# A change to a kernel

A Trainium2 kernel in raw Bass. Each change is traced through the code before it is run; then its result is given, and at the end why.

## The inputs

From the reference program:

~~~python
D_MODEL = 1024
BATCH = 1
SEQ = 256
DEPTH = 1
DEC_BATCH = 8
DEC_SEQ = 8
PAST_LEN = 2048
PAGE_SIZE = 128
MIX_WIDTH = D_MODEL
RET_WIDTH = MIX_WIDTH // 2
RET_HEADS = 4
RET_HEAD_DIM = RET_WIDTH // RET_HEADS
MLSTM_WIDTH = MIX_WIDTH - RET_WIDTH
MLSTM_HEADS = 4
MLSTM_HEAD_DIM = MLSTM_WIDTH // MLSTM_HEADS
CONV_WIDTH = 4
CHUNK = 128
ROPE_BASE = 10000.0
N_EXPERTS = 32
TOP_K = 4
D_FF = D_MODEL
SWIGLU_LIMIT = 7.0
SWIGLU_ALPHA = 1.702
EXPERT_BLOCK = 128
N_MOD = 6
EPS = 1e-6
PROJ_SIZES = (RET_WIDTH, RET_WIDTH, RET_WIDTH, RET_WIDTH, 2 * MLSTM_WIDTH, MLSTM_WIDTH, MLSTM_WIDTH, MLSTM_HEADS, MLSTM_HEADS)
PROJ_COLS = sum(PROJ_SIZES)
kernel_name = 'hybrid_retention_mlstm_moe_step'
_drawn_inputs = setup_inputs
def setup_inputs(seed: int = 0) -> dict:
    key = jax.random.key(seed)
    ks = iter(jax.random.split(key, 32))
    f32 = jnp.float32
    def nrm(shape, scale):
        return jax.random.normal(next(ks), shape, f32) * scale
    return {
        'x_prompt': nrm((BATCH, SEQ, D_MODEL), 1.0),
        'x_sample': nrm((DEC_BATCH, DEC_SEQ, D_MODEL), 1.0),
        'c_prompt': nrm((BATCH, D_MODEL), 1.0),
        'c_sample': nrm((DEC_BATCH, D_MODEL), 1.0),
        'state_ret': nrm((DEPTH, DEC_BATCH, RET_HEADS, RET_HEAD_DIM, RET_HEAD_DIM), 0.5),
        'state_mlstm_c': nrm((DEPTH, DEC_BATCH, MLSTM_HEADS, MLSTM_HEAD_DIM, MLSTM_HEAD_DIM), 0.5),
        'state_mlstm_n': nrm((DEPTH, DEC_BATCH, MLSTM_HEADS, MLSTM_HEAD_DIM), 0.5),
        'state_mlstm_m': nrm((DEPTH, DEC_BATCH, MLSTM_HEADS), 1.0),
        'state_conv': nrm((DEPTH, DEC_BATCH, CONV_WIDTH - 1, 2 * MLSTM_WIDTH), 1.0),
        'w_mod': nrm((DEPTH, D_MODEL, N_MOD * D_MODEL), 0.5 * D_MODEL ** -0.5),
        'b_mod': nrm((DEPTH, N_MOD * D_MODEL), 0.02),
        'g_mix': 1.0 + nrm((DEPTH, D_MODEL), 0.02),
        'g_ffn': 1.0 + nrm((DEPTH, D_MODEL), 0.02),
        'w_in': nrm((DEPTH, D_MODEL, PROJ_COLS), D_MODEL ** -0.5),
        'b_igate': nrm((DEPTH, MLSTM_HEADS), 0.1),
        'b_fgate': jnp.linspace(3.0, 6.0, MLSTM_HEADS, dtype=f32)[None, :] + nrm((DEPTH, MLSTM_HEADS), 0.1),
        'w_conv': nrm((DEPTH, CONV_WIDTH, 2 * MLSTM_WIDTH), CONV_WIDTH ** -0.5),
        'b_conv': nrm((DEPTH, 2 * MLSTM_WIDTH), 0.02),
        'g_ret': 1.0 + nrm((DEPTH, RET_HEADS, RET_HEAD_DIM), 0.02),
        'g_mlstm': 1.0 + nrm((DEPTH, MLSTM_HEADS, MLSTM_HEAD_DIM), 0.02),
        'w_out': nrm((DEPTH, MIX_WIDTH, D_MODEL), MIX_WIDTH ** -0.5),
        'w_router': nrm((DEPTH, D_MODEL, N_EXPERTS), D_MODEL ** -0.5),
        'b_router': nrm((DEPTH, N_EXPERTS), 0.01),
        'w_up': nrm((DEPTH, N_EXPERTS, D_MODEL, 2 * D_FF), D_MODEL ** -0.5),
        'b_up': nrm((DEPTH, N_EXPERTS, 2 * D_FF), 0.02),
        'w_down': nrm((DEPTH, N_EXPERTS, D_FF, D_MODEL), D_FF ** -0.5),
        'b_down': nrm((DEPTH, N_EXPERTS, D_MODEL), 0.02),
        'g_final': 1.0 + nrm((D_MODEL,), 0.02),
    }
def setup_inputs(seed=0):
    import zlib
    import numpy as np
    out = dict(_drawn_inputs(seed))
    spreads = {}
    factors = {'g_ffn': 3.414,
     'g_ret': 7.69,
     'g_mlstm': 8.0,
     'b_router': 5.831,
     'b_up': 8.0,
     'b_down': 33.583,
     'g_final': 9.349}
    for name, (base, spread) in spreads.items():
        noise = np.random.default_rng([zlib.crc32(name.encode()), seed]).standard_normal(out[name].shape)
        drawn = base * np.exp(spread * noise) if base else spread * noise
        out[name] = __import__('jax').numpy.asarray(drawn.astype(out[name].dtype))
    for name, factor in factors.items():
        out[name] = (out[name] * factor).astype(out[name].dtype)
    return out
~~~

## The kernel

This version passes the check below. Parts that the changes do not touch are left out, as marked.

~~~python
import numpy as np
import concourse.bass as bass
from concourse import mybir
from contextlib import ExitStack
D = 1024
KD = D // 128
SEQ, NSEQ, TS = 256, 8, 8
NTOK = SEQ + NSEQ * TS
NT = 3
ROWS = [128, 128, 64]
H = 4
HD = 128
NE = 32
# ... lines 14 to 16 left out
PAST = 2048
BIG_BLOCK = 128
SIZES = (32, 64, 128)
ROUNDS = -(-NTOK // BIG_BLOCK)
SLOT = 4096
def log_gamma():
    return np.log1p(-np.exp2(-5.0 - np.arange(H, dtype=np.float32))).astype(np.float32)
def constant_tables():
# ... lines 25 to 43 left out
    pos = np.stack([i, i + 128, PAST + i % TS], 1).astype(f)
# ... lines 45 to 47 left out
    t["sin"] = np.sin(ang).astype(f).reshape(128, NT * 64)
    idx = np.stack([i, i, i % TS], 1).astype(f)
    length = np.array([128, 128, TS], f)
# ... lines 51 to 57 stand in the diff
def gate_selectors():
    s = np.zeros((128, 4, NTOK), np.float32)
    cond = np.concatenate([np.zeros(SEQ, int), 1 + np.arange(NSEQ * TS) // TS])
# ... lines 61 to 63 left out
def build(nc, a):
    F32, BF, I32, U32 = mybir.dt.float32, mybir.dt.bfloat16, mybir.dt.int32, mybir.dt.uint32
    ALU, ACT, AX = mybir.AluOpType, mybir.ActivationFunctionType, mybir.AxisListType
    X = AX.X
    tabs = constant_tables()
# ... lines 69 to 75 stand in the diff
            n = int(np.prod(shape))
            assert off + n <= WORDS, (off, shape)
            v = mem[:, off:off + n]
            if len(shape) == 1:
                return v
            names = "abcd"[:len(shape)]
            return v.rearrange(f"p ({' '.join(names)}) -> p {' '.join(names)}",
                               **{k: s for k, s in zip(names, shape)})
        def at_bf(off, *shape):
            n = int(np.prod(shape))
            v = mem[:, off:off + n // 2].bitcast(BF)
            if len(shape) == 1:
                return v
            names = "abcd"[:len(shape)]
            return v.rearrange(f"p ({' '.join(names)}) -> p {' '.join(names)}",
                               **{k: s for k, s in zip(names, shape)})
# ... lines 92 to 94 left out
        def take(n):
            o = cursor[0]
            cursor[0] += n
            assert cursor[0] <= WORDS, cursor[0]
            return o
# ... lines 100 to 103 left out
        CW = cursor[0] - C0
        def K(name, *shape):
            v = tabs[name]
            return at(const_off[name], *(shape or (v.shape[1],)))
        ident = K("ident")
        ones = K("ones")
        cT = at(take(KD * 32), KD, 32)
        parT = at(take(KD * 32), KD, 32)
        coefA = at(take(KD * 9), KD, 9)
        coefF = at(take(KD * 9), KD, 9)
        stat = at(take(160), 160)
        gt = {k: at(take(NT * H), NT, H) for k in
              ("ipre", "fpre", "fabs", "b", "g", "M", "mt", "mprev", "wint", "expm", "wk", "btot", "mlast")}
        igf = at(take(16), 16)
        m0all = at(take(32), NSEQ, H)
        m0tok = at(take(4), 4)
        cdec = at(take(64), 2, 32)
        nT = at(take(64), 2, 32)
        wg = at(take(KD * 8), KD, 8)
# ... lines 123 to 129 stand in the diff
        take(33)
        hr = at(take(4), 4)
        mv2 = at(take(8), H, 2)
        top8 = at(take(24), NT, 8)
        idx8 = mem[:, cursor[0]:cursor[0] + 24].bitcast(U32).rearrange("p (t k) -> p t k", t=NT)
        take(24)
        idxf = at(take(24), NT, 8)
        nmax = at(take(4), 4)
        logit = at(take(96), NT, 32)
        pexp = at(take(96), NT, 32)
        ss = at(take(8), 8)
        halves = at(take(4), 4)
        rs = at(take(8), 8)
        B0 = cursor[0]
        o = B0
        hT = at(o, KD, NTOK)
        comb = at(o + 1024, H, HD + 1)
        nrm = at(o + 1540, H, 128)
        xg = at(o, KD, 128)
        Pg = at(o + 1024, NT, 128); G = at(o + 1408, NTOK); P = at_bf(o + 1728, NT, 128)
# ... lines 150 to 156 stand in the diff
        acc = yfin; gateA = yfin; o += 3072
        mo = at(o, NT, 512); rg = at(o + 1536, NT, 512); xin = at(o, NT, D)
        h2p = at_bf(o, 3, NT, D); o += 3072
        rq = at(o, NT, 512); crow = at(o, D); o += 1536
        gateF = at(o, NT, D)
        gnorm = at(o, 2, 512)
        xpp = at(o, KD, 3 + SEQ); xps = at(o + KD * (3 + SEQ), KD, NSEQ, 3 + TS)
        o += KD * (3 + SEQ) + KD * NSEQ * (3 + TS)
# ... lines 165 to 177 stand in the diff
        assert o <= WORDS, o
        o = 4 * SLOT
        S0_near = at(o, 2, NSEQ, HD + 1); bmod = at(o, 12, 128); o += 2 * NSEQ * (HD + 1)
# ... lines 181 to 190 left out
        brows = at(4 * SLOT, 3 * D)
# ... lines 192 to 196 left out
        EARLY = 3
        SPLIT = [(0, 0), (1, 0), (0, 1), (2, 0), (1, 1), (0, 2), (2, 1), (1, 2), (2, 2)]
# ... lines 199 to 203 left out
        def S(name):
            if name not in sems:
                sems[name] = ctx.enter_context(nc.semaphore(name))
            return sems[name]
# ... lines 208 to 220 left out
        def flat(bank0, n):
            return psum[:, bank0:bank0 + -(-n // 512), :].rearrange("p b n -> p (b n)")[:, 0:n]
        def chained(eng, name):
            n = [0]
            def step(ins):
                n[0] += 1
                ins.then_inc(S(name), 1)
                eng.wait_ge(S(name), n[0])
# ... lines 229 to 263 left out
        def tok(t):
            return slice(128 * t, 128 * t + ROWS[t])
        block = ctx.enter_context(nc.Block())
        @block.sync
        def _(sp):
# ... lines 269 to 281 left out
            def load_state(i):
                src = a["state_mlstm_c"] if i >= H else a["state_ret"]
# ... lines 284 to 292 left out
            def expert_chunk(e, c):
                if c < 4:
                    src = a["w_up"][0][e, 256 * c:256 * (c + 1), :].rearrange("(j p) n -> p j n", p=128)
                    dst = at(c * SLOT, 2, 2 * D)
                else:
                    src = a["w_down"][0][e, 512 * (c - 4):512 * (c - 3), :].rearrange("(j p) n -> p j n", p=128)
                    dst = at(c * SLOT, 4, D)
# ... lines 300 to 327 left out
        def _(pe):
# ... lines 329 to 331 left out
            def take_chunk(n):
                pe.wait_ge(loaded[n % 4], 16 * (n // 4 + 1))
                return slot8(n % 4)
# ... lines 335 to 355 left out
            def cumulate():
                pe.wait_ge(S("logf_ready"), 1)
                for t in range(NT):
                    n = ROWS[t]
                    tri = K("tri") if t < 2 else K("triS")
# ... lines 361 to 396 left out
            for n in range(4, 20):
# ... lines 398 to 468 left out
                if name == "rv":
                    for h in range(2 * H):
                        src = (rq, rk)[h // H]
# ... lines 472 to 485 left out
            def scores(g):
                kind, t = GROUPS[g]
                n = ROWS[t]
                src = qkT if kind else rT
# ... lines 490 to 496 left out
            for g, (kind, t) in enumerate(GROUPS):
                n = ROWS[t]
                w = HD + kind
                src = qkT if kind else rT
# ... lines 501 to 553 left out
            pe.transpose(psum[0:4, 0, 128:256], Cst[:, 1, :, HD], ident).then_inc(S("n_rows"), 1)
            def turn_mixed(k, i):
                y = (rg, mo)[k // H]
                if i >= 6:
                    pe.wait_ge(S("evac2"), i - 5)
                for t in range(NT):
                    last = pe.transpose(psum[:, i % 6, tok(t)], y[0:ROWS[t], t, 128 * (k % H):128 * (k % H) + 128],
                                        ident[0:ROWS[t], 0:ROWS[t]])
# ... lines 562 to 573 stand in the diff
            pe.wait_ge(S("y_ready"), 5)
            pe.wait_ge(S("combined"), 6)
# ... lines 576 to 579 left out
            gate_rows(EARLY, 4)
            pe.wait_ge(S("y_ready"), 6)
# ... lines 582 to 642 stand in the diff
                    for k in range(KD):
                        for part in range(3):
# ... lines 645 to 734 left out
                        pe.wait_ge(S("added"), 3 * its + 2)
                    scatter(its, t)
            for part in range(3):
                pe.wait_ge(S(f"part{part}"), NT)
            gather(0, None)
            with pe.Fori(0, NE) as e:
                count = pe.value_load(counts_i[0:1, bass.ds(e, 1)], min_val=0, max_val=NTOK)
                count_next = pe.value_load(counts_i[0:1, bass.ds(e + 1, 1)], min_val=0, max_val=NTOK)
                expert(0, e, e, count, count_next)
            most = pe.value_load(counts_i[0:1, NE:NE + 1], min_val=0, max_val=NTOK)
# ... lines 745 to 753 left out
        def _(act):
            for dst, src in ((prow[0:4, :], a["w_conv"][0]), (prow[4:5, :], a["b_conv"]),
                             (prow[5:6, :], a["g_mix"]), (prow[6:7, :], a["g_ffn"]),
                             (prow[7:31, :], a["state_conv"][0].rearrange("b j n -> (b j) n"))):
                act.dma_start(dst, src).then_inc(S("params_in"), 16)
# ... lines 759 to 763 left out
            def evac(name, pairs):
# ... lines 765 to 767 left out
                act.copy(*pairs[-1]).then_inc(S("evacuated"), 1)
# ... lines 769 to 772 left out
            for t in range(4):
                src = a["b_mod"][0].rearrange("(n t j) -> t n j", t=4, j=128)[t]
                act.dma_start(bmod[32 * t:32 * t + 32, :, :], src.partition_broadcast(32)).then_inc(S("bmod_in"), 16)
            act.dma_start(wg[:, :, :], a["w_in"][0][:, 4096:4104].rearrange("(k p) n -> p k n", p=128)).then_inc(S("small_in"), 16)
            act.dma_start(igf[:, 0:4], a["b_igate"][0].partition_broadcast(128)).then_inc(S("small_in"), 16)
            act.dma_start(igf[:, 4:8], a["b_fgate"][0].partition_broadcast(128)).then_inc(S("small_in"), 16)
            act.dma_start(wr[:, :, :], a["w_router"][0].rearrange("(k p) n -> p k n", p=128)).then_inc(S("small_in"), 16)
# ... lines 780 to 785 left out
            def evac_modT(n):
                src = psum[:, bq(f"modT{n}"), 0:128].rearrange("p (t c) -> p t c", t=4)[:, :, 0:9]
# ... lines 788 to 819 left out
            for n in range(4, 20):
# ... lines 821 to 829 left out
                else:
                    for t in range(NT):
                        b = bq(f"{name}_{t}")
                        if name == "mv":
                            def dst(n_, c0, c1):
                                return vaug[0:n_, t, c0 // 128:c1 // 128, 0:128]
                        else:
                            def dst(n_, c0, c1):
                                return DST[name][0:n_, t, c0:c1]
                        if t < 2:
                            src = psum[:, b, :]
                            if name == "mv":
                                src = src.rearrange("p (h e) -> p h e", h=4)
                            evac(f"{name}_{t}", [(dst(128, 0, 512), src)])
                        else:
                            pairs = []
                            for u in range(2):
                                src = psum[64 * u:64 * u + 64, b, 0:256]
                                if name == "mv":
                                    src = src.rearrange("p (h e) -> p h e", h=2)
# ... lines 850 to 892 left out
            act.dma_start(a["m_s"][0], gt["mt"][TS - 1:64:TS, 2, :]).then_inc(S("state_out"), 16)
# ... lines 894 to 897 left out
            for i in range(2 * H):
                act.wait_ge(S("carriedS"), i + 1)
                dst = a["c_s"] if i >= H else a["ret_s"]
# ... lines 901 to 904 left out
            act.copy(tmpB[0:4, 1, :], psum[0:4, 0, 128:256]).then_inc(S("n_copied"), 1)
# ... lines 906 to 910 left out
            act.dma_start(sel.rearrange("p u t -> p (u t)"), a["selectors"]).then_inc(S("sel_in"), 16)
            act.dma_start(x2[:, 0:2, :], a["x_prompt"][0].rearrange("(t p) d -> p t d", p=128)).then_inc(S("x2_in"), 16)
            act.dma_start(x2[0:64, 2, :], a["x_sample"].rearrange("b t d -> (b t) d")).then_inc(S("x2_in"), 16)
            def evac2(i, dst, n, cols=512):
                act.wait_ge(S("proj2"), i + 1)
                act.copy(dst, psum[0:n, i % 6, 0:cols]).then_inc(S("evac2"), 1)
# ... lines 917 to 922 left out
                    i += 1
            act.wait_ge(S("y_ready"), len(GROUPS))
# ... lines 925 to 953 stand in the diff
                last = act.activation(pexp[0:n, t, :], logit[0:n, t, :], ACT.Exp, bias=nmax[0:n, t:t + 1])
            last.then_inc(S("softmax_exp"), 1)
            def copy_gathered(i, count):
                def copy(slots):
                    act.wait_ge(S("gathered"), i + 1)
                    act.copy(xg[:, :, 0:slots], flat(4, D).rearrange("p (k s) -> p k s", k=KD)[:, :, 0:slots])\
                       .then_inc(S("xg_ready"), 1)
                by_size(act, count, copy)
            def expert(r, e, it, count, count_next):
# ... lines 963 to 968 left out
                def turned(slots):
                    n = 8 * slots
                    act.wait_ge(S("act_turned"), it + 1)
                    act.copy(actT.rearrange("p j s -> p (j s)")[:, 0:n], flat(0, n)).then_inc(S("actT_ready"), 1)
# ... lines 973 to 977 left out
                act.copy(G, psum[:, 7, 0:NTOK]).then_inc(S("G_ready"), 1)
                act.wait_ge(used[4], it + 1)
# ... lines 980 to 985 stand in the diff
            with act.Fori(0, NE) as e:
                count = act.value_load(counts_i[0:1, bass.ds(e, 1)], min_val=0, max_val=NTOK)
                count_next = act.value_load(counts_i[0:1, bass.ds(e + 1, 1)], min_val=0, max_val=NTOK)
                expert(0, e, e, count, count_next)
            most = act.value_load(counts_i[0:1, NE:NE + 1], min_val=0, max_val=NTOK)
# ... lines 991 to 998 left out
            for t in range(NT):
                act.wait_ge(S("x3_ready"), t + 1)
                act.wait_ge(S("squares"), 6 + t)
                act.activation(gt_.rearrange("p u n -> p (u n)")[0:ROWS[t], :], x2[0:ROWS[t], t, :], ACT.Square,
                               accum_out=ss[0:ROWS[t], t:t + 1]).then_inc(S("squares"), 1)
            act.wait_ge(S("y_final"), 2)
            act.dma_start(a["y_prompt"][0].rearrange("(t p) d -> p t d", p=128), x2[:, 0:2, :]).then_inc(S("y_out"), 16)
            act.wait_ge(S("y_final"), 3)
            act.dma_start(a["y_sample"].rearrange("b t d -> (b t) d"), x2[0:64, 2, :]).then_inc(S("y_out"), 16)
# ... lines 1008 to 1011 left out
        def _(pool):
# ... lines 1013 to 1024 left out
            def rstd(out, src, scale):
                step(pool.tensor_scalar(out, src, scale, EPS, ALU.mult, ALU.add))
                return pool.tensor_tensor(out, out, halves[0:out.shape[0], 0:out.shape[1]], ALU.pow)
# ... lines 1028 to 1068 left out
            def mask_queries(i):
                q = (qkT if i >= H else rT)[:, i % H, SEQ:NTOK].rearrange("p (b t) -> p b t", b=NSEQ)
                pool.tensor_copy(QM[:, i % 2, :, 0:TS], q).then_inc(S("qmask_ready"), 1)
# ... lines 1072 to 1077 left out
            def head_rstd(g):
                pool.wait_ge(S("moments"), g + 1)
                n = ROWS[GROUPS[g][1]]
                rstd(hr[0:n, :], mv2[0:n, :, 1], 1.0).then_inc(S("head_rstd"), 1)
# ... lines 1082 to 1104 left out
            pool.wait_ge(S("y_ready"), len(GROUPS))
            pool.wait_ge(S("state_out"), 16 * STORES)
            pool.wait_ge(S("S0_out"), 16 * 2 * H)
# ... lines 1108 to 1131 stand in the diff
            def pick_bias(e):
                col = bass.ds(e, 1) if not isinstance(e, int) else slice(e, e + 1)
                pool.tensor_copy(bsel, K("biasrow")[:, col].to_broadcast([128, 128])).then_inc(S("bsel_ready"), 1)
# ... lines 1135 to 1137 left out
            pool.wait_ge(S("counts_ready"), 1)
# ... lines 1139 to 1145 left out
            for t in range(NT):
                pool.wait_ge(S("squares"), 7 + t)
                n = ROWS[t]
                rstd(rs[0:n, t:t + 1], ss[0:n, t:t + 1], 1.0 / D).then_inc(S("rstd3"), 1)
        @block.vector
        def _(dve):
            step = chained(dve, "dve_step")
            TT, TSC, STT = dve.tensor_tensor, dve.tensor_scalar, dve.scalar_tensor_tensor
            dve.wait_ge(S("rstd_ready"), 1)
# ... lines 1155 to 1157 left out
            def modulate(src, coef, n0, g_row, sem):
                step(STT(coef, modT[:, n0 + 8:n0 + 16, :], 1.0,
                         parT[:, :, g_row:g_row + 1].to_broadcast([128, KD, 9]), ALU.add, ALU.mult))
                for k in range(KD):
                    TSC(hT[:, k, 0:SEQ], src[:, k, 0:SEQ], coef[:, k, 0:1], modT[:, n0 + k, 0:1], ALU.mult, ALU.add)
                def seqs(v):
                    return v[:, :, SEQ:NTOK].rearrange("p k (b t) -> p k b t", b=NSEQ)
                def cols(v):
                    return v.unsqueeze(3).to_broadcast([128, KD, NSEQ, TS])
                step(TT(seqs(hT), seqs(src), cols(coef[:, :, 1:9]), ALU.mult))
                TT(seqs(hT), seqs(hT), cols(modT[:, n0:n0 + 8, 1:9]), ALU.add).then_inc(S(sem), 1)
# ... lines 1169 to 1374 left out
            for g in range(len(GROUPS)):
# ... lines 1376 to 1381 left out
                    carry(g + 1)
                norm_end(g)
                if samples:
# ... lines 1385 to 1463 stand in the diff
                    dve.wait_ge(S("gathered"), i)
                sl = K("slots")[:, bass.ds(r * 128, 128)] if not isinstance(r, int) else \
                    K("slots")[:, r * 128:r * 128 + 128]
# ... lines 1467 to 1470 left out
            def expert(r, e, it, count):
# ... lines 1472 to 1482 left out
                def swiglu(slots):
# ... lines 1484 to 1488 left out
                    TSC(g_, gate_in, 7.0, None, ALU.min).then_inc(S("gate_ready"), 1)
                    TSC(l_, lin_in, 7.0, -7.0, ALU.min, ALU.max).then_inc(S("lin_clipped"), 1)
                    dve.wait_ge(S("lin_clipped"), it + 1)
                    dve.wait_ge(S("gate_ready"), it + 1)
                    STT(l_, l_, 1.0, g_, ALU.add, ALU.mult).then_inc(S("lin_gated"), 1)
# ... lines 1494 to 1499 left out
            def add_scattered(it):
                for t in range(NT):
                    dve.wait_ge(S("scattered"), 3 * it + t + 1)
                    v = acc[:, t, :] if t < 2 else acc[:, 2, 0:512]
                    src = flat((6, 4, 6)[t], D if t < 2 else 512)
                    TT(v, v, src, ALU.add).then_inc(S("added"), 1)
                dve.wait_ge(S("added"), 3 * it + 4)
            def finish(its):
# ... lines 1508 to 1513 left out
                for t in range(NT):
                    n = ROWS[t]
                    dve.wait_ge(S("scattered"), 3 * its + t + 1)
                    if t < 2:
                        TT(acc[:, t, :], flat(6 - 2 * t, D), gateF[:, t, :], ALU.mult).then_inc(S("added"), 1)
                        dve.wait_ge(S("added"), 3 * its + 2 + t)
                    else:
                        for u in range(2):
                            cols = slice(512 * u, 512 * u + 512)
                            last = TT(acc[0:64, 2, cols], psum[64 * u:64 * u + 64, 6, :], gateF[0:64, 2, cols], ALU.mult)
# ... lines 1524 to 1530 stand in the diff
                step(TT(pexp[0:n, t, :], pexp[0:n, t, :], route[0:n, t, :], ALU.mult))
                step(dve.reduce_sum(nmax[0:n, t:t + 1], pexp[0:n, t, :], X))
                step(dve.reciprocal(nmax[0:n, t:t + 1], nmax[0:n, t:t + 1]))
                step(TSC(gate[0:n, t, 0:NE], pexp[0:n, t, :], nmax[0:n, t:t + 1], None, ALU.mult))
            for part in range(3):
                dve.wait_ge(S(f"part{part}"), NT)
# ... lines 1537 to 1579 left out
~~~

## The check

Each version is built for the chip and then run in the instruction-level simulator with its race detector on. The run must end, and the outputs must be finite and agree with the reference within bounds. A version can fail by a data race, a semaphore race, a deadlock, NaN or inf, wrong values, a read of memory that it has not written, or a refusal by the build. The simulator fills memory that was never written with NaN and refuses most reads of bytes that still belong to an earlier tile. The race detector takes semaphore waits and drains, with what follows from them, as order. Queue order serves between TensorE's matmuls and transposes, except in the row-tile case below; on another engine it does not order a compute instruction's write after an earlier compute instruction's read, whatever the distance. It also counts as data races, when nothing orders them, two engines on one PSUM bank and 32-partition quadrant, reads included; two matmuls from different row tiles of one tiling mode into one bank and quadrant; and two Pool instructions in which different Q7 cores both read or both write the same 16 partitions, the cores being counted from each operand's start partition. A wait on an engine's compute instruction covers its earlier compute instructions. Most reads of SBUF or PSUM bytes last written under another tensor's name are refused, padding included.

## Change 1, to the kernel above

~~~diff
--- before.py
+++ after.py
@@ -51,7 +51,7 @@
     t["qdec"] = np.exp(lg * (idx[:, :, None] + 1)).astype(f).reshape(128, NT * H)
     t["kdec"] = (np.exp(lg * (length[None, :, None] - 1 - idx[:, :, None])) * f(SCALE)).astype(f).reshape(128, NT * H)
     t["seqmask"] = ((i[:, None] // TS) == np.arange(NSEQ)[None, :]).astype(f)
-    t["slots"] = np.tile(np.arange(ROUNDS * 128, dtype=f), (128, 1))
+    t["slots"] = np.tile(np.arange(1, ROUNDS * 128 + 1, dtype=f), (128, 1))
     t["biasrow"] = ((i[:, None] % 32 == np.arange(33)[None, :] % NE) & (i[:, None] // 32 != 1)).astype(f)
     t["eidx"] = np.tile(np.arange(32, dtype=f), (128, 1))
     return {k: np.ascontiguousarray(v.astype(f)) for k, v in t.items()}
@@ -69,7 +69,7 @@
     lg = log_gamma()
     ctx = ExitStack()
     with ctx:
-        WORDS = 53110
+        WORDS = 53200
         mem = ctx.enter_context(nc.sbuf_tensor("mem", [128, WORDS], F32))
         psum = ctx.enter_context(nc.psum_tensor("psum", [128, 8, 512], F32))
         def at(off, *shape):
@@ -123,7 +123,9 @@
         wr = at(take(KD * NE), KD, NE)
         pos = at(take(NT * 33), NT, 33)
         gate = at(take(NT * 33), NT, 33)
-        route = at(take(NT * NE), NT, NE)
+        route = at_bf(take(NT * NE // 2), NT, NE)
+        tri_bf = at_bf(take(64), 128)
+        ones_bf = at_bf(take(64), 128)
         brout = at(take(NE), NE)
         counts = at(take(33), 33)
         counts_i = mem[:, cursor[0]:cursor[0] + 33].bitcast(I32)
@@ -150,7 +152,7 @@
         bsel = at_bf(o + 1920, 128)
         o += KD * NTOK
         modr = at(o, 12, 128)
-        bparts = at_bf(o, 3 * D)
+        yd = at(o, 2, 512)
         o += 1536
         modT = at(o, 48, 9); o += 432
         rk = at(o, NT, 512); rv = at(o + 1536, NT, 512); yfin = at(o, NT, D); prow = at(o + 1536, D)
@@ -165,13 +167,13 @@
         o5 = o
         qkT = at(o, KD, NTOK); o += KD * NTOK
         rT = at(o, KD, NTOK); xnT = rT; o += KD * NTOK
-        x2 = at(o5 + 296, NT, D)
-        sel = at(o5 + 3368, 4, NTOK)
-        xnT2 = at(o5 + 4648, KD, NTOK); lgT = at(o5 + 4648, NTOK)
-        gt_ = at(o5 + 3368, 2, 512); sg = at(o5 + 4392, 2, 512); li = at(o5 + 5416, 2, 512)
-        actT = at(o5 + 6440, KD, 128); yd = at(o5 + 7464, 2, 512)
+        x2 = at(o5 + 200, NT, D)
+        sel = at(o5 + 3272, 4, NTOK)
+        lgT = at(o5 + 4552, NTOK)
+        gt_ = at(o5 + 3272, 2, 512); sg = at(o5 + 4296, 2, 512); li = at(o5 + 5320, 2, 512)
+        actT = at(o5 + 6344, KD, 128); bparts = at_bf(o5 + 7368, 3 * D)
         gfin = li
-        assert o5 + 7464 + 1024 <= WORDS, o5 + 8488
+        assert o5 + 7368 + 1536 <= WORDS, o5 + 8904
         vaug = at(o, NT, H, HD + 1); o += NT * H * (HD + 1)
         Wm = at(o, NT, H, 128); o += 1536
         tmpA = at(o, H, 128); o += 512
@@ -562,12 +564,19 @@
                 last.then_inc(S("proj2"), 1)
             def gate_rows(i0, n0):
                 i = i0
+                late = i0 > EARLY
                 for t in range(NT):
                     for n in range(2):
-                        if i >= 6:
+                        if late:
+                            if i >= i0 + 2:
+                                pe.wait_ge(S("evac2"), i - 1)
+                            else:
+                                pe.wait_ge(S("residual"), 5 + i - i0)
+                        elif i >= 6:
                             pe.wait_ge(S("evac2"), i - 5)
+                        b = 6 + i % 2 if late else i % 6
                         for u in range(4):
-                            last = pe.matmul(psum[0:ROWS[t], i % 6, 128 * u:128 * u + 128], sel[:, u, tok(t)],
+                            last = pe.matmul(psum[0:ROWS[t], b, 128 * u:128 * u + 128], sel[:, u, tok(t)],
                                              modr[:, n0 + n, :], start=True, stop=True)
                         last.then_inc(S("proj2"), 1)
                         i += 1
@@ -582,61 +591,82 @@
             for k in range(EARLY, KD):
                 turn_mixed(k, k + 6)
             pe.wait_ge(S("evac2"), KD + 6)
-            for t in range(NT):
-                for u in range(2):
-                    i = 2 * t + u
-                    w = take_chunk(20 + u)
-                    if i >= 2:
-                        pe.wait_ge(S("residual"), i - 1)
-                    for k in range(KD):
-                        if t < 2:
-                            last = pe.matmul(psum[:, 6 + u, :], hT[:, k, tok(t)], w[:, k, :],
-                                             start=(k == 0), stop=(k == KD - 1))
-                            continue
-                        for v in range(2):
-                            last = pe.matmul(psum[64 * v:64 * v + 64, 6 + u, 0:256], hT[:, k, tok(t)],
-                                             w[:, k, 256 * v:256 * v + 256], start=(k == 0), stop=(k == KD - 1))
-                    last.then_inc(S("outproj"), 1)
+            def out_product(t, u):
+                i = 2 * t + u
+                w = take_chunk(20 + u)
+                if i >= 2:
+                    pe.wait_ge(S("residual"), i - 1)
+                for k in range(KD):
+                    if t < 2:
+                        last = pe.matmul(psum[:, 6 + u, :], hT[:, k, tok(t)], w[:, k, :],
+                                         start=(k == 0), stop=(k == KD - 1))
+                        continue
+                    for v in range(2):
+                        last = pe.matmul(psum[64 * v:64 * v + 64, 6 + u, 0:256], hT[:, k, tok(t)],
+                                         w[:, k, 256 * v:256 * v + 256], start=(k == 0), stop=(k == KD - 1))
+                last.then_inc(S("outproj"), 1)
+            def turn_normed(t):
+                n = ROWS[t]
+                pe.wait_ge(S("xn2_ready"), t + 1)
+                if t:
+                    pe.wait_ge(S("h2_ready"), t)
+                for k in range(KD):
+                    last = pe.transpose(flat(0, D)[:, 128 * k:128 * k + n], yfin[0:n, t, 128 * k:128 * k + 128],
+                                        ident[0:n, 0:n])
+                last.then_inc(S("xn2_turned"), 1)
+            def route_tile(t):
+                pe.wait_ge(S("h2_ready"), t + 1)
+                for k in range(KD):
+                    last = pe.matmul(psum[0:32, 4, tok(t)], wr[:, k, :], hT[:, k, tok(t)],
+                                     start=(k == 0), stop=(k == KD - 1))
+                last.then_inc(S("routerT"), 1)
+            def turn_logits(t):
+                n = ROWS[t]
+                pe.wait_ge(S("lgT_ready"), t + 1)
+                pe.transpose(psum[0:n, 5, 32 * t:32 * t + 32], lgT[0:32, tok(t)], ident[0:32, 0:32])\
+                    .then_inc(S("logits"), 1)
+            def turn_rows(t):
+                pe.wait_ge(S("h2_ready"), t + 1)
+                if t:
+                    pe.wait_ge(S("part0"), t)
+                    pe.wait_ge(S("rest0"), t)
+                for k in range(KD):
+                    last = pe.transpose(flat(2, D)[0:ROWS[t], 128 * k:128 * k + 128], hT[:, k, tok(t)], ident)
+                last.then_inc(S("h2_rows"), 1)
+            def place_tile(t):
+                n = ROWS[t]
+                pe.wait_ge(S("route_ready"), t + 1)
+                for s in range(t):
+                    pe.matmul(psum[0:n, 5, 128 + 32 * t:160 + 32 * t], ones_bf[:, 0:n], route[:, s, :],
+                              start=(s == 0), stop=False)
+                pe.matmul(psum[0:n, 5, 128 + 32 * t:160 + 32 * t], tri_bf[0:n, 0:n], route[0:n, t, :],
+                          start=(t == 0), stop=True)
+                pe.matmul(psum[:, 5, 256:288], ones_bf[0:n, :], route[0:n, t, :], start=(t == 0),
+                          stop=(t == NT - 1)).then_inc(S("places"), 1)
+            out_product(0, 0)
+            out_product(0, 1)
+            out_product(1, 0)
+            turn_normed(0)
+            out_product(1, 1)
+            route_tile(0)
+            turn_rows(0)
+            out_product(2, 0)
+            turn_logits(0)
+            out_product(2, 1)
             pe.wait_ge(S("outproj"), 6)
             pe.nop().then_inc(used[0], 1)
             pe.nop().then_inc(used[1], 1)
+            turn_normed(1)
+            route_tile(1)
+            turn_normed(2)
+            turn_rows(1)
+            turn_logits(1)
+            route_tile(2)
+            turn_rows(2)
+            turn_logits(2)
+            for t in range(NT):
+                place_tile(t)
             gate_rows(KD + 6, 10)
-            pe.wait_ge(S("xn2_ready"), 3)
-            i = KD + 12
-            for k in range(KD):
-                pe.wait_ge(S("evac2"), i - 5)
-                for t in range(NT):
-                    last = pe.transpose(psum[:, i % 6, tok(t)], yfin[0:ROWS[t], t, 128 * k:128 * k + 128],
-                                        ident[0:ROWS[t], 0:ROWS[t]])
-                last.then_inc(S("proj2"), 1)
-                i += 1
-            pe.wait_ge(S("h2_ready"), 1)
-            for k in range(KD):
-                last = pe.matmul(psum[0:32, 6, 0:NTOK], wr[:, k, :], hT[:, k, :], start=(k == 0), stop=(k == KD - 1))
-            last.then_inc(S("routerT"), 1)
-            for t in range(NT):
-                pe.wait_ge(S("evac2"), KD * 2 + 12)
-                if t == 2:
-                    pe.wait_ge(S("rest0"), 1)
-                for k in range(KD):
-                    b = 2 * (t % 2) + k // 4
-                    last = pe.transpose(psum[0:ROWS[t], b, 128 * (k % 4):128 * (k % 4) + 128], hT[:, k, tok(t)], ident)
-                last.then_inc(S("h2_rows"), 1)
-            pe.wait_ge(S("lgT_ready"), 1)
-            for t in range(NT):
-                last = pe.transpose(psum[0:ROWS[t], 7, 32 * t:32 * t + 32], lgT[0:32, tok(t)], ident[0:32, 0:32])
-            last.then_inc(S("logits"), 1)
-            pe.wait_ge(S("route_ready"), 1)
-            for t in range(NT):
-                n = ROWS[t]
-                for s in range(t):
-                    pe.matmul(psum[0:n, 6, 32 * t:32 * t + 32], ones[:, 0:n], route[:, s, :], start=(s == 0), stop=False)
-                pe.matmul(psum[0:n, 6, 32 * t:32 * t + 32], K("tri")[0:n, 0:n], route[0:n, t, :],
-                          start=(t == 0), stop=True)
-            for s in range(NT):
-                last = pe.matmul(psum[:, 6, 96:128], ones[0:ROWS[s], :], route[0:ROWS[s], s, :], start=(s == 0),
-                                 stop=(s == NT - 1))
-            last.then_inc(S("places"), 1)
             def gather(i, count):
                 def products(slots):
                     pe.wait_ge(S("P_ready"), i + 1)
@@ -925,29 +955,44 @@
             for k in range(EARLY, KD):
                 evac2(i, hT[:, k, :], 128, NTOK)
                 i += 1
-            for t in range(NT):
+            def square_tile(t):
                 act.wait_ge(S("residual"), 2 * t + 2)
                 act.wait_ge(S("squares"), 3 + t)
-                act.activation(yd.rearrange("p u n -> p (u n)")[0:ROWS[t], :], x2[0:ROWS[t], t, :], ACT.Square,
+                act.activation(li.rearrange("p u n -> p (u n)")[0:ROWS[t], :], x2[0:ROWS[t], t, :], ACT.Square,
                                accum_out=ss[0:ROWS[t], 3 + t:4 + t]).then_inc(S("squares"), 1)
-            for t in range(NT):
-                for u in range(2):
-                    evac2(i, gateF[0:ROWS[t], t, 512 * u:512 * u + 512], ROWS[t])
-                    i += 1
-            for k in range(KD):
-                evac2(i, xnT2[:, k, :], 128, NTOK)
-                i += 1
-            act.wait_ge(S("routerT"), 1)
-            act.copy(lgT[0:32, :], psum[0:32, 6, 0:NTOK]).then_inc(S("lgT_ready"), 1)
-            for t, part in SPLIT:
+            def copy_logits(t):
+                act.wait_ge(S("routerT"), t + 1)
+                act.copy(lgT[0:32, tok(t)], psum[0:32, 4, tok(t)]).then_inc(S("lgT_ready"), 1)
+            def take_part(t, part):
                 n = ROWS[t]
                 if part == 0:
                     act.wait_ge(S("h2_rows"), t + 1)
-                    src = flat(2 * (t % 2), D)[0:n]
+                    src = flat(2, D)[0:n]
                 else:
                     act.wait_ge(S(f"rest{part - 1}"), t + 1)
                     src = yfin[0:n, t, :]
                 act.copy(h2p[0:n, part, t, :], src).then_inc(S(f"part{part}"), 1)
+            square_tile(0)
+            square_tile(1)
+            copy_logits(0)
+            take_part(0, 0)
+            take_part(0, 1)
+            square_tile(2)
+            take_part(0, 2)
+            copy_logits(1)
+            take_part(1, 0)
+            copy_logits(2)
+            take_part(2, 0)
+            take_part(1, 1)
+            take_part(1, 2)
+            take_part(2, 1)
+            take_part(2, 2)
+            for t in range(NT):
+                for u in range(2):
+                    act.wait_ge(S("proj2"), i + 1)
+                    act.copy(gateF[0:ROWS[t], t, 512 * u:512 * u + 512], psum[0:ROWS[t], 6 + i % 2, :])\
+                        .then_inc(S("evac2"), 1)
+                    i += 1
             act.wait_ge(S("softmax_in"), 1)
             for t in range(NT):
                 n = ROWS[t]
@@ -980,6 +1025,7 @@
                 act.wait_ge(used[5], it + 1)
                 act.copy(yd.rearrange("p u n -> p (u n)"), flat(2, D)).then_inc(S("y_copied"), 1)
             act.wait_ge(S("P_zero"), 1)
+            act.wait_ge(S("yd_zero"), 1)
             act.nop().then_inc(S("G_ready"), 1)
             act.nop().then_inc(S("y_copied"), 1)
             copy_gathered(0, None)
@@ -1108,24 +1154,25 @@
             for q in range(4):
                 pool.dma_start(brows[32 * q:32 * q + 32, 0:2 * D], a["b_up"][0]).then_inc(S("brows_in"), 16)
                 pool.dma_start(brows[32 * q:32 * q + 32, 2 * D:3 * D], a["b_down"][0]).then_inc(S("brows_in"), 16)
-            pool.wait_ge(S("squares"), 6)
-            rstd(rs[:, 0:3], ss[:, 3:6], 1.0 / D).then_inc(S("rstd_ready"), 1)
-            pool.wait_ge(S("residual"), 6)
-            pool.wait_ge(S("rstd_ready"), 2)
             step(pool.memset(h2p[64:128, :, 2, :], 0.0))
+            pool.memset(P, 0.0)
+            pool.memset(G, 0.0)
+            pool.tensor_copy(tri_bf, K("tri"))
+            pool.tensor_copy(ones_bf, ones).then_inc(S("P_zero"), 1)
             pool.wait_ge(S("brows_in"), 16 * 8)
-            pool.wait_ge(S("proj2"), KD + 12)
             step(pool.tensor_copy(bparts, brows))
             step(pool.tensor_tensor(brows[64:128, :], brows[64:128, :], bparts[64:128, :], ALU.subtract))
-            pool.wait_ge(S("h2_rows"), NT)
-            pool.memset(G, 0.0)
-            pool.memset(yd, 0.0)
-            pool.memset(P, 0.0).then_inc(S("P_zero"), 1)
-            pool.wait_ge(S("P_zero"), 1)
             step(pool.tensor_copy(bparts[64:128, :], brows[64:128, :]))
-            step(pool.tensor_tensor(brows[96:128, :], brows[96:128, :], bparts[96:128, :], ALU.subtract))
-            pool.tensor_copy(bparts[96:128, :], brows[96:128, :]).then_inc(S("bias_split"), 1)
-            pool.wait_ge(S("bias_split"), 1)
+            for t in range(NT):
+                pool.wait_ge(S("squares"), 4 + t)
+                n = ROWS[t]
+                rstd(rs[0:n, t:t + 1], ss[0:n, 3 + t:4 + t], 1.0 / D).then_inc(S("rstd_ready"), 1)
+                if t == 0:
+                    step(pool.tensor_tensor(brows[96:128, :], brows[96:128, :], bparts[96:128, :], ALU.subtract))
+                    pool.tensor_copy(bparts[96:128, :], brows[96:128, :]).then_inc(S("bias_split"), 1)
+                    pool.wait_ge(S("bias_split"), 1)
+            pool.wait_ge(S("proj2"), KD + 12)
+            pool.memset(yd, 0.0).then_inc(S("yd_zero"), 1)
             def expert(r, e, it):
                 pool.wait_ge(used[4], it + 1)
                 pick_bias(e + 1)
@@ -1385,79 +1432,98 @@
                     carry(g + 1)
                 if more:
                     combine(g + 1)
+            step(STT(coefF, modT[:, 32:40, :], 1.0, parT[:, :, 6:7].to_broadcast([128, KD, 9]), ALU.add, ALU.mult))
+            step(dve.memset(pos, 0.0))
             dve.wait_ge(S("x2_in"), 32)
             dve.wait_ge(S("evac2"), KD + 6)
-            for t in range(NT):
-                n = ROWS[t]
-                for u in range(2):
-                    i = 2 * t + u
-                    dve.wait_ge(S("outproj"), i + 1)
-                    xs = x2[0:n, t, 512 * u:512 * u + 512]
-                    ga = gateA[0:n, t, 512 * u:512 * u + 512]
-                    if t < 2:
-                        step(TT(ga, psum[0:n, 6 + u, :], ga, ALU.mult))
-                    else:
-                        for v in range(2):
-                            gv = ga[:, 256 * v:256 * v + 256]
-                            last = TT(gv, psum[64 * v:64 * v + 64, 6 + u, 0:256], gv, ALU.mult)
-                        step(last)
-                    TT(xs, xs, ga, ALU.add).then_inc(S("residual"), 1)
-            dve.wait_ge(S("rstd_ready"), 2)
-            for t in range(NT):
+            def residual(t, u):
+                n = ROWS[t]
+                dve.wait_ge(S("outproj"), 2 * t + u + 1)
+                xs = x2[0:n, t, 512 * u:512 * u + 512]
+                ga = gateA[0:n, t, 512 * u:512 * u + 512]
+                if t < 2:
+                    step(TT(ga, psum[0:n, 6 + u, :], ga, ALU.mult))
+                else:
+                    for v in range(2):
+                        gv = ga[:, 256 * v:256 * v + 256]
+                        last = TT(gv, psum[64 * v:64 * v + 64, 6 + u, 0:256], gv, ALU.mult)
+                    step(last)
+                TT(xs, xs, ga, ALU.add).then_inc(S("residual"), 1)
+            def normalise(t):
+                dve.wait_ge(S("rstd_ready"), 2 + t)
                 TSC(yfin[0:ROWS[t], t, :], x2[0:ROWS[t], t, :], rs[0:ROWS[t], t:t + 1], None, ALU.mult)\
                     .then_inc(S("xn2_ready"), 1)
-            dve.wait_ge(S("evac2"), 2 * KD + 12)
-            modulate(xnT2, coefF, 24, 6, "h2_ready")
+            def modulate_tile(t):
+                dve.wait_ge(S("xn2_turned"), t + 1)
+                src = flat(0, D).rearrange("p (k s) -> p k s", k=KD)
+                if t < 2:
+                    for k in range(KD):
+                        last = TSC(hT[:, k, tok(t)], src[:, k, :], coefF[:, k, 0:1], modT[:, 24 + k, 0:1],
+                                   ALU.mult, ALU.add)
+                    last.then_inc(S("h2_ready"), 1)
+                    return
+                def seqs(v):
+                    return v.rearrange("p k (b t) -> p k b t", b=NSEQ)
+                def cols(v):
+                    return v.unsqueeze(3).to_broadcast([128, KD, NSEQ, TS])
+                dst = seqs(hT[:, :, SEQ:NTOK])
+                step(TT(dst, seqs(src[:, :, 0:64]), cols(coefF[:, :, 1:9]), ALU.mult))
+                TT(dst, dst, cols(modT[:, 24:32, 1:9]), ALU.add).then_inc(S("h2_ready"), 1)
             def leave_rest(t, part):
                 n = ROWS[t]
                 dve.wait_ge(S(f"part{part}"), t + 1)
                 rest = yfin[0:n, t, :]
-                before = rest if part else flat(2 * (t % 2), D)[0:n]
+                before = rest if part else flat(2, D)[0:n]
                 TT(rest, before, h2p[0:n, part, t, :], ALU.subtract).then_inc(S(f"rest{part}"), 1)
-            leave_rest(0, 0)
-            leave_rest(1, 0)
-            leave_rest(0, 1)
-            dve.wait_ge(S("logits"), 1)
-            for t in range(NT):
-                n = ROWS[t]
-                TT(logit[0:n, t, :], psum[0:n, 7, 32 * t:32 * t + 32], brout[0:n, :], ALU.add)\
-                    .then_inc(S("logits_biased"), 1)
-            leave_rest(2, 0)
-            dve.wait_ge(S("logits_biased"), NT)
-            for t in range(NT):
-                last = dve.max(top8[0:ROWS[t], t, :], logit[0:ROWS[t], t, :])
-            step(last)
-            for t in range(NT):
-                dve.max_index(idx8[0:ROWS[t], t, :], top8[0:ROWS[t], t, :], logit[0:ROWS[t], t, :])
-                last = TSC(nmax[0:ROWS[t], t:t + 1], top8[0:ROWS[t], t, 0:1], -1.0, None, ALU.mult)
-            last.then_inc(S("softmax_in"), 1)
-            dve.wait_ge(S("softmax_in"), 1)
-            for t in range(NT):
-                last = dve.tensor_copy(idxf[0:ROWS[t], t, :], idx8[0:ROWS[t], t, :])
-            step(last)
-            for k in range(4):
-                for t in range(NT):
-                    n = ROWS[t]
+            def choose(t):
+                n = ROWS[t]
+                dve.wait_ge(S("logits"), t + 1)
+                step(TT(logit[0:n, t, :], psum[0:n, 5, 32 * t:32 * t + 32], brout[0:n, :], ALU.add))
+                step(dve.max(top8[0:n, t, :], logit[0:n, t, :]))
+                dve.max_index(idx8[0:n, t, :], top8[0:n, t, :], logit[0:n, t, :])
+                last = TSC(nmax[0:n, t:t + 1], top8[0:n, t, 0:1], -1.0, None, ALU.mult)
+                if t == NT - 1:
+                    last.then_inc(S("softmax_in"), 1)
+                    dve.wait_ge(S("softmax_in"), 1)
+                else:
+                    step(last)
+                step(dve.tensor_copy(idxf[0:n, t, :], idx8[0:n, t, :]))
+                for k in range(4):
                     if k == 0:
                         last = TSC(route[0:n, t, :], K("eidx")[0:n, :], idxf[0:n, t, 0:1], None, ALU.is_equal)
                     else:
                         last = STT(route[0:n, t, :], K("eidx")[0:n, :], idxf[0:n, t, k:k + 1], route[0:n, t, :],
                                    ALU.is_equal, ALU.add)
-                if k < 3:
-                    step(last)
-            last.then_inc(S("route_ready"), 1)
-            leave_rest(1, 1)
-            leave_rest(2, 1)
-            step(dve.memset(pos, 0.0))
-            dve.wait_ge(S("places"), 1)
+                    if k < 3:
+                        step(last)
+                last.then_inc(S("route_ready"), 1)
+            def locate(t):
+                n = ROWS[t]
+                dve.wait_ge(S("places"), t + 1)
+                dve.wait_ge(S("route_ready"), t + 1)
+                return TT(pos[0:n, t, 0:NE], psum[0:n, 5, 128 + 32 * t:160 + 32 * t], route[0:n, t, :], ALU.mult)
+            residual(0, 0)
+            residual(0, 1)
+            normalise(0)
+            residual(1, 0)
+            modulate_tile(0)
+            residual(1, 1)
+            normalise(1)
+            leave_rest(0, 0)
+            residual(2, 0)
+            leave_rest(0, 1)
+            residual(2, 1)
+            modulate_tile(1)
+            normalise(2)
+            choose(0)
+            modulate_tile(2)
+            leave_rest(1, 0)
+            choose(1)
+            leave_rest(2, 0)
+            choose(2)
             for t in range(NT):
-                n = ROWS[t]
-                last = TT(pos[0:n, t, 0:NE], psum[0:n, 6, 32 * t:32 * t + 32], route[0:n, t, :], ALU.mult)
+                last = locate(t)
             step(last)
-            step(TSC(pos, pos, -1.0, None, ALU.add))
-            step(dve.tensor_copy(counts[:, 0:NE], psum[:, 6, 96:128]))
-            step(dve.reduce_max(counts[:, NE:NE + 1], counts[:, 0:NE], X))
-            dve.tensor_copy(counts_i, counts).then_inc(S("counts_ready"), 1)
             dve.wait_ge(S("P_zero"), 1)
             def one_hot(r, e, i):
                 if not isinstance(i, int) or i > 0:
@@ -1524,7 +1590,11 @@
                         finish_step(last)
                     TT(x2[0:n, t, :], x2[0:n, t, :], acc[0:n, t, :], ALU.add).then_inc(S("x3_ready"), 1)
             one_hot(0, 0, 0)
-            dve.wait_ge(S("route_ready"), 1)
+            leave_rest(1, 1)
+            leave_rest(2, 1)
+            step(dve.tensor_copy(counts[:, 0:NE], psum[:, 5, 256:288]))
+            step(dve.reduce_max(counts[:, NE:NE + 1], counts[:, 0:NE], X))
+            dve.tensor_copy(counts_i, counts).then_inc(S("counts_ready"), 1)
             dve.wait_ge(S("softmax_exp"), 1)
             for t in range(NT):
                 n = ROWS[t]
~~~

### Trace

1. Hunks in order.
 - `slots` now holds 1..384.
 - WORDS goes from 53110 to 53200.
 - `route` becomes bf16 (48 words); `tri_bf` and `ones_bf` take 64 words each.
 - `yd` moves into the `modr` area, and `bparts` moves to o5+7368.
 - x2, sel, lgT, gt_, sg, li and actT move down 96 words; `xnT2` is gone.
 - PE: late gate rows use banks 6/7. The out-projection is split by tile and interleaved with `turn_normed` (banks 0-1), `route_tile` (bank 4), `turn_logits` and `place_tile` (bank 5), and `turn_rows` (banks 2-3).
 - ACT: squares go into `li`, logits are copied per tile, and the gateF evacuation moves last.
 - Pool: the memsets of P and G come early, rstd is per tile, and `yd_zero` is new.
 - DVE: work is per tile, and counts are computed after `one_hot`.

2. Slots and pos. An unrouted token has pos 0, a routed one has its inclusive rank 1.. . The `-1.0` step is gone and slots start at 1, so round 0 compares 1..128. This is the same matching as before. `step(dve.memset(pos, 0.0))` precedes the writes, so rows 64:128 of tile 2 are 0 and match no slot.

3. Space. Takes change by -96+48+64+64 = +80 words, and WORDS grows by 90. 53200 words are 212800 bytes; about 208 KiB are usable, so `mem` fits, with next to nothing over. The value of o5 depends on table sizes in lines left out, so `o5 + 8904 <= WORDS` cannot be formed from the printed lines.

4. Neighbours of x2. `gateF = at(o, NT, D)` covers o..o+3072. o then grows by 8*259 + 8*8*11 = 2072+704 = 2776, which gives o5. gateF therefore ends at o5+296, exactly where x2 used to begin. With x2 at o5+200, gateF[:, 2, 928:1024] and x2[:, 0, 0:96] are the same words. ACT writes gateF[0:64, 2, 512:1024] after the residual of tile 0 is in x2, and `finish` then adds acc to x2[:, 0]. Prompt tokens 0..63 get a gate value in place of the residual in 96 columns. This is a value fault. The ACT read of x2 in `square_tile(0)` is ordered before that write by the wait `squares >= 4` in `square_tile(1)`, so this overlap gives no race there.

5. sel, lgT, li. sel is o5+3272..4552 (1280 words), and lgT starts at 4552 and ends at 4872. li starts at 5320. The early writes of lgT and li miss sel, which late `gate_rows` still reads. These close by address.

6. yd over modr. Late `gate_rows` reads modr with proj2 indices 14..19. Pool waits `proj2 >= KD + 12` = 20 before the memset of yd. ACT waits `yd_zero` before its `y_copied` nop. Ordered.

7. Early memsets of P and G. Removed waits ahead of them: squares 6, residual 6, rstd_ready 2, proj2 KD+12 and, decisively, `pool.wait_ge(S("h2_rows"), NT)`. Where do P and G lie? `hT = at(o, KD, NTOK)` with o = B0 covers B0..B0+2560. G is B0+1408..1728, and P is B0+1728..1920 (384 bf16 = 192 words). G falls on hT[:, 4, 128:] and hT[:, 5, 0:128]; P falls on hT[:, 5, 128:320]. The memsets stand in the middle of the life of hT.

8. Who uses those bytes then? ACT, after `act.wait_ge(S("y_ready"), len(GROUPS))`, runs `evac2(i, hT[:, k, :], 128, NTOK)` for k = 3..7, so k = 4 and k = 5 write them. PE `out_product` reads hT[:, k, tok(t)] for all k. DVE `modulate_tile` writes them again. Pool's waits before the memsets are y_ready 6, `state_out`, `S0_out` and its own step after the h2p memset. Does any of these follow evac2 of k = 4 or 5? y_ready comes before it; state_out and S0_out are state-store counts. Neither ACT, PE nor DVE waits for `P_zero` before touching hT: the printed waits on it are in ACT before `copy_gathered` and in DVE before `one_hot`. Pool writes and ACT writes of hT[:, 5, :] are unordered, and so are Pool writes and the PE reads in `out_product(0, 0)`. This is a data race whatever the timing. Even without it, `modulate_tile` would leave P and G nonzero later.

9. The h2p memset covers rows 64:128 of tile 2 of each part, words 1024..1536, 2560..3072 and 4096..4608. Those are the tile 2 parts of mo, rg and rq, whose used rows are 0:64. Disjoint by partition for the `turn_mixed` reads `y[0:ROWS[t], t, ...]`.

10. Bank 4. `route_tile(1)` on PE follows `turn_logits(0)`, which waits lgT_ready 1, the ACT read of bank 4. `route_tile(2)` follows `turn_logits(1)` with lgT_ready 2. Ordered.

11. Bank 5. `choose(0)` on DVE reads psum[0:128, 5, 0:32] after logits 1. `turn_logits(1)` writes columns 32:64 of the same bank and quadrants. PE's waits before it are h2_ready 2, xn2_ready 3, part0 1, rest0 1 and lgT_ready 2. All DVE signals among them are issued before `choose(0)` (`modulate_tile(1)`, `normalise(2)`, `leave_rest(0, 0)`). Nothing orders the DVE read against this PE write. The Trainium skill's PSUM page makes a TensorE write and a VectorE read in one bank and quadrant a collision even on disjoint columns. `place_tile(0)` needs only route_ready 1 and similarly can meet `choose(1)` reading.

12. Banks 0-3. `turn_normed(t)` waits h2_ready t, the DVE read of banks 0-1. `turn_rows(t)` waits part0 t and rest0 t, both readers of banks 2-3. Late gate rows on banks 6/7 wait residual 5 and 6, then evac2 i-1, which covers index i-2 on that bank. These close.

13. Deadlock check. DVE `modulate_tile(0)` needs xn2_turned 1, and PE reaches `turn_normed(0)` after `out_product(1, 0)`, which needs residual 1. `out_product(1, 1)` needs residual 2, issued before normalise(0). `out_product(2, 0)` needs residual 3, before modulate_tile(0), and `out_product(2, 1)` needs residual 4. No cycle appears.

14. Weighing. The early memset of P and G over live hT is unordered with ACT and PE on every schedule and is met first. The bank 5 conflict follows. The x2/gateF overlap would give wrong values only later. The unseen o5 leaves a small chance of a build assert. The forecast is a data race.

Verdict before the run: it fails with a data race (chance of passing: 2 in 100).

### Result

The version failed with a data race.

~~~text
RaceCondition: Single-core race (core 0)
WRITE(mem) without proper synchronization with prior op WRITE(mem) which is Pool instruction #108, but this WRITE is only synchronized with Pool instructions through #97.
Prior Instruction I-3300 :  PL Memset out=[dt.float32@mem_set+30693:[[53200, 128], [1, 320]]] mode=Const constant=0 
Current Instruction I-2892 : ACT TensorCopy wait:S[proj2]>=11 out=[dt.float32@mem_set+30565:[[53200, 128], [1, 320]]] in=[dt.float32@psum_set+2048:[[4096, 128], [1, 320]]]  update:S[evac2]++1
~~~

## Trying a fix

Steps 7 and 8 found it: Pool #108 clears `G` at mem+30693, inside `hT[:, 4, :]` at 30565, which ACT I-2892 writes after `proj2` 11. The clears need `h2_rows`. Also mended: bank 5 reads, its accumulation bits, the x2/gateF overlap, unwaited Pool cores.

~~~diff
--- before.py
+++ after.py
@@ -153,5 +153,5 @@
         o += KD * NTOK
         modr = at(o, 12, 128)
-        yd = at(o, 2, 512)
+        actT = at(o - 512, KD, 128); yd = at(o + 512, 2, 512)
         o += 1536
         modT = at(o, 48, 9); o += 432
@@ -168,9 +168,9 @@
         qkT = at(o, KD, NTOK); o += KD * NTOK
         rT = at(o, KD, NTOK); xnT = rT; o += KD * NTOK
-        x2 = at(o5 + 200, NT, D)
-        sel = at(o5 + 3272, 4, NTOK)
-        lgT = at(o5 + 4552, NTOK)
-        gt_ = at(o5 + 3272, 2, 512); sg = at(o5 + 4296, 2, 512); li = at(o5 + 5320, 2, 512)
-        actT = at(o5 + 6344, KD, 128); bparts = at_bf(o5 + 7368, 3 * D)
+        x2 = at(o5 + 296, NT, D)
+        sel = at(o5 + 3368, 4, NTOK)
+        lgT = at(o5 + 4648, NTOK)
+        gt_ = at(o5 + 3368, 2, 512); sg = at(o5 + 4392, 2, 512); li = at(o5 + 5416, 2, 512)
+        bparts = at_bf(o5 + 7368, 3 * D)
         gfin = li
         assert o5 + 7368 + 1536 <= WORDS, o5 + 8904
@@ -624,4 +624,6 @@
                 n = ROWS[t]
                 pe.wait_ge(S("lgT_ready"), t + 1)
+                if t:
+                    pe.wait_ge(S("route_ready"), t)
                 pe.transpose(psum[0:n, 5, 32 * t:32 * t + 32], lgT[0:32, tok(t)], ident[0:32, 0:32])\
                     .then_inc(S("logits"), 1)
@@ -634,14 +636,17 @@
                     last = pe.transpose(flat(2, D)[0:ROWS[t], 128 * k:128 * k + 128], hT[:, k, tok(t)], ident)
                 last.then_inc(S("h2_rows"), 1)
-            def place_tile(t):
-                n = ROWS[t]
-                pe.wait_ge(S("route_ready"), t + 1)
-                for s in range(t):
-                    pe.matmul(psum[0:n, 5, 128 + 32 * t:160 + 32 * t], ones_bf[:, 0:n], route[:, s, :],
-                              start=(s == 0), stop=False)
-                pe.matmul(psum[0:n, 5, 128 + 32 * t:160 + 32 * t], tri_bf[0:n, 0:n], route[0:n, t, :],
-                          start=(t == 0), stop=True)
-                pe.matmul(psum[:, 5, 256:288], ones_bf[0:n, :], route[0:n, t, :], start=(t == 0),
-                          stop=(t == NT - 1)).then_inc(S("places"), 1)
+            def place_tiles():
+                pe.wait_ge(S("route_ready"), NT)
+                for t in range(NT):
+                    n = ROWS[t]
+                    for s in range(t):
+                        pe.matmul(psum[0:n, 5, 128 + 32 * t:160 + 32 * t], ones_bf[:, 0:n], route[:, s, :],
+                                  start=(s == 0), stop=False)
+                    pe.matmul(psum[0:n, 5, 128 + 32 * t:160 + 32 * t], tri_bf[0:n, 0:n], route[0:n, t, :],
+                              start=(t == 0), stop=True)
+                for s in range(NT):
+                    last = pe.matmul(psum[:, 5, 256:288], ones_bf[0:ROWS[s], :], route[0:ROWS[s], s, :],
+                                     start=(s == 0), stop=(s == NT - 1))
+                last.then_inc(S("places"), 1)
             out_product(0, 0)
             out_product(0, 1)
@@ -665,6 +670,5 @@
             turn_rows(2)
             turn_logits(2)
-            for t in range(NT):
-                place_tile(t)
+            place_tiles()
             gate_rows(KD + 6, 10)
             def gather(i, count):
@@ -767,4 +771,5 @@
             for part in range(3):
                 pe.wait_ge(S(f"part{part}"), NT)
+            pe.wait_ge(S("evac2"), KD + 12)
             gather(0, None)
             with pe.Fori(0, NE) as e:
@@ -1156,8 +1161,6 @@
                 pool.dma_start(brows[32 * q:32 * q + 32, 2 * D:3 * D], a["b_down"][0]).then_inc(S("brows_in"), 16)
             step(pool.memset(h2p[64:128, :, 2, :], 0.0))
-            pool.memset(P, 0.0)
-            pool.memset(G, 0.0)
             pool.tensor_copy(tri_bf, K("tri"))
-            pool.tensor_copy(ones_bf, ones).then_inc(S("P_zero"), 1)
+            step(pool.tensor_copy(ones_bf, ones))
             pool.wait_ge(S("brows_in"), 16 * 8)
             step(pool.tensor_copy(bparts, brows))
@@ -1169,7 +1172,11 @@
                 rstd(rs[0:n, t:t + 1], ss[0:n, 3 + t:4 + t], 1.0 / D).then_inc(S("rstd_ready"), 1)
                 if t == 0:
+                    pool.wait_ge(S("rstd_ready"), 2)
                     step(pool.tensor_tensor(brows[96:128, :], brows[96:128, :], bparts[96:128, :], ALU.subtract))
                     pool.tensor_copy(bparts[96:128, :], brows[96:128, :]).then_inc(S("bias_split"), 1)
                     pool.wait_ge(S("bias_split"), 1)
+            pool.wait_ge(S("h2_rows"), NT)
+            pool.memset(G, 0.0)
+            pool.memset(P, 0.0).then_inc(S("P_zero"), 1)
             pool.wait_ge(S("proj2"), KD + 12)
             pool.memset(yd, 0.0).then_inc(S("yd_zero"), 1)
@@ -1500,5 +1507,5 @@
             def locate(t):
                 n = ROWS[t]
-                dve.wait_ge(S("places"), t + 1)
+                dve.wait_ge(S("places"), 1)
                 dve.wait_ge(S("route_ready"), t + 1)
                 return TT(pos[0:n, t, 0:NE], psum[0:n, 5, 128 + 32 * t:160 + 32 * t], route[0:n, t, :], ALU.mult)
@@ -1525,4 +1532,5 @@
                 last = locate(t)
             step(last)
+            step(dve.tensor_copy(counts[:, 0:NE], psum[:, 5, 256:288]))
             dve.wait_ge(S("P_zero"), 1)
             def one_hot(r, e, i):
@@ -1593,5 +1601,4 @@
             leave_rest(1, 1)
             leave_rest(2, 1)
-            step(dve.tensor_copy(counts[:, 0:NE], psum[:, 5, 256:288]))
             step(dve.reduce_max(counts[:, NE:NE + 1], counts[:, 0:NE], X))
             dve.tensor_copy(counts_i, counts).then_inc(S("counts_ready"), 1)
~~~

`h2_rows` 3 follows the last use of `hT`, and `P_zero` still precedes `one_hot`. Bank 5 is now handed over by `route_ready` and one `places` signal, the counts are summed contiguously and copied before `gather`, and x2 clears gateF within 53200 words. No wait cycle appears. The risks are uses of `actT` or `yd` in left-out lines, since both now share dead `hT` and `modr` words, and ordering of the early `bparts` writes. On balance a pass is likelier than not. Chance of passing: 72 in 100.

The patched version failed with a data race.

~~~text
RaceCondition: Single-core race (core 0)
READ(mem) without proper synchronization with prior op WRITE(mem) which is DVE instruction #395, but this READ is only synchronized with DVE instructions through #393.
Prior Instruction I-4010 : DVE TensorCopy wait:S[dve_step]>=93 out=[dt.int32@mem_set+28952:[[53200, 128], [1, 33]]] in=[dt.float32@mem_set+28919:[[53200, 128], [1, 33]]]  update:S[counts_ready]++1
Current Instruction I-1748 :  PE TensorLoad out=[R[PE_tmp_load_mem_1741]] in=[dt.int32@mem_set:R[PE_tmp_1746][[53200, 1], [1, 1]], dt.int32@mem_set:R[PE_tpb_base_hi][[53200, 1], [1, 1]]] 
~~~

### A second try, on top of the first

The first fault is gone and another that it hid now shows. DVE #395 is the final copy from `counts` to `counts_i` at mem+28952, signalling `counts_ready`; PE I-1748, a `value_load`, reads there, synchronized only through DVE #393. The change moved that copy behind `one_hot(0, 0, 0)`. Before it, the `P_ready` 1 that `gather(0, None)` awaits came later than the copy and so covered it. Now `P_ready`, `part0` to `part2` and the earlier signals all permit an early read, and no printed PE line waits for `counts_ready`. ACT has the same slip: its `value_load` lines rely on `gathered`, which follows PE's products and not the counts. PE and ACT each need `counts_ready` 1 before their loops, and it can stand after their first gather work; Pool already waits for it ahead of its own `value_load`. Waiting there keeps the counts behind `one_hot`.

~~~diff
--- before.py
+++ after.py
@@ -773,4 +773,5 @@
             pe.wait_ge(S("evac2"), KD + 12)
             gather(0, None)
+            pe.wait_ge(S("counts_ready"), 1)
             with pe.Fori(0, NE) as e:
                 count = pe.value_load(counts_i[0:1, bass.ds(e, 1)], min_val=0, max_val=NTOK)
@@ -1035,4 +1036,5 @@
             act.nop().then_inc(S("y_copied"), 1)
             copy_gathered(0, None)
+            act.wait_ge(S("counts_ready"), 1)
             with act.Fori(0, NE) as e:
                 count = act.value_load(counts_i[0:1, bass.ds(e, 1)], min_val=0, max_val=NTOK)
~~~

Both waits cover the copy into `counts_i` before the first `value_load`. They close no cycle: DVE reaches the copy after `part1` 3 and `places` 1, which ACT and PE have already issued. DVE's later steps cover its own reads. The count stays 1 and no space moves. What remains is a fault in the expert loop that this one hid, through the moved `actT` and `yd` or a left-out SP read of the counts. Chance of passing: 78 in 100.

The patched version passed the check.

The run confirms that the race over `hT` and the early read of `counts_i` are gone in the simulator; it was not run on a chip. The patch cures both. It gives up the early clears of `P` and `G`, and it holds all place products until `route_ready` 3. `turn_logits` waits for the whole of `choose`, although its read of bank 5 ends sooner. The bank 5, gateF, `evac2` and Pool waits hunks were not tested alone, nor was ACT's `counts_ready` wait.

## Why change 1 failed

The deciding rule is the check's: a write needs synchronisation with another engine's earlier write of the same bytes. The Trainium skill's architecture page likewise calls unsynchronised access to the same memory a real hazard. Before the change, `pool.wait_ge(S("h2_rows"), NT)` stood ahead of both clears.

On a chip. A memset landing after the copy zeroes out-projection input, and `modulate_tile` overwrites the zeros in G and P on any timing (not run).

The second fault falls under the matching rule for a read: it needs synchronisation with the write that made its data, and a signal sent before that write does not cover it.

The trace in hindsight. The forecast of a data race was right. Steps 7 and 8 decided it, with the right words of G and the missing `h2_rows` wait. Step 3 left the o5 sum open and step 8 rested on printed waits; the result bears both out, since the version was built and the detector found the two writes unordered.

Step 4's overlap of gateF and x2 and step 11's bank 5 conflict were never reached by a run; the patched version has neither, with x2 back at `o5 + 296` and `route_ready` waits added.

Step 1 noted that the counts move behind `one_hot`, but the trace missed that the printed lines of PE and ACT then load `counts_i` with no wait for `counts_ready`; the second run showed this for PE. It also missed two faults in bank 5 that no run showed. `place_tile` keeps the counts group open while a later tile's first matmul with `start` clears its bits. The counts copy then reads that bank after `one_hot`, when `gather` may already write banks 4 and 5. The trace missed a Pool fault too, which no run showed either. The change dropped `pool.wait_ge(S("rstd_ready"), 2)` between `rstd`, which starts at partition 0, and the subtraction on `brows[96:128, :]`. With the Q7 cores counted from the start partition, different cores then serve partitions 96 to 127 in the two instructions with no wait between them; the first patch restores that wait.

To carry over. When a clear of an overlaid buffer is moved earlier, compute which words it shares with every live view, and list the removed waits that had held it until those views' last use. When a producer is moved later, check that each reader is still ordered after it, by its own signal or by one that still follows it.
